# A change to a kernel

A Trainium2 kernel in raw Bass. Each change is traced through the code before it is run; then its result is given, and at the end why.

## The inputs

From the reference program:

~~~python
D_MODEL = 1024
BATCH = 1
SEQ = 256
DEPTH = 2
N_MEM = 256
EPS = 1e-6
A_WIDTH = 512
CONV_WIDTH = 3
POOL_WINDOWS = (2, 4, 8, 16)
POOL_GROUP = 128
B_WIDTH = 512
C_HEADS = 8
C_LATENT = 128
C_HEAD_DIM = 64
IDX_HEADS = 8
IDX_DIM = 64
DSA_TOPK_MAX = 256
Q_BLOCK = 128
REL_BUCKETS = 32
REL_MAX_DIST = 128
D_HEADS = 4
D_KEY = 128
D_VAL = 128
CHUNK = 64
X_HEADS = 4
X_HEAD_DIM = 256
N_KEYS = 128
N_EXPERTS = 16384
PEER_HEADS = 8
PEER_QDIM = 256
PEER_HALF = 128
PEER_TOPK = 16
PEER_BLOCK = 128
EVEN_SPLITS = (512, 512, 512, 512)
ODD_SPLITS = (1024, 128, 512, 64, 8, 512, 512, 512, 512)
EVEN_IN = 2048
ODD_IN = 3784
MIX_WIDTH = 1024
BLOCK = 128
MLA_HEADS = 8
MLA_Q_LORA = 256
MLA_KV_LORA = 128
MLA_NOPE = 64
MLA_ROPE = 32
MLA_V = 64
ROPE_BASE = 10000.0
DIL_HEADS = 8
DIL_HEAD_DIM = 64
DIL_PATTERNS = ((128, 1), (512, 4), (2048, 16))
SWA_Q_HEADS = 16
SWA_KV_HEADS = 2
SWA_HEAD_DIM = 64
SWA_WINDOW = 128
D_FF = -(-8 * D_MODEL // (3 * 256)) * 256
N_ODD = DEPTH // 2
def setup_inputs(seed=0):
    out = dict(first_inputs(seed))
    for name, value in second_inputs(seed + 1).items():
        if name != "x":
            out[name + "_2"] = value
    return out
def setup_inputs(seed=0):
    import zlib
    import numpy as np
    out = dict(_drawn_inputs(seed))
    spreads = {}
    factors = {'even_pool_scale': 2.901,
     'odd_kv_norm': 8.0,
     'odd_hg_norm': 6.684,
     'mem_norm': 5.988,
     'xattn_norm': 7.456,
     'peer_norm': 4.487,
     'e_q_norm_2': 7.498,
     'e_kv_norm_2': 4.002,
     'ffn_norm_2': 2.745,
     'o_sinks_2': 3.558}
    for name, (base, spread) in spreads.items():
        noise = np.random.default_rng([zlib.crc32(name.encode()), seed]).standard_normal(out[name].shape)
        drawn = base * np.exp(spread * noise) if base else spread * noise
        out[name] = __import__('jax').numpy.asarray(drawn.astype(out[name].dtype))
    for name, factor in factors.items():
        out[name] = (out[name] * factor).astype(out[name].dtype)
    return out
~~~

## The kernel

This version passes the check below. Parts that the changes do not touch are left out, as marked.

~~~python
from contextlib import ExitStack
import concourse.bass as bass
from concourse import mybir
import numpy as np
P = 128
T = 256
NT = T // P
D = 1024
DC = D // P
EPS = 1e-6
BLK = 1024
SLOTS = 2
# ... lines 13 to 17 left out
HIGH = 3.3e38
# ... lines 19 to 23 left out
D_FF = 2816
FC = D_FF // P
# ... lines 26 to 43 left out
NORMS = [("mix0", DC, "mix_norm", 0), ("mem", DC, "mem_norm", 0), ("x0", DC, "xattn_norm", 0),
         ("peer0", DC, "peer_norm", 0), ("mix1", DC, "mix_norm", 8), ("x1", DC, "xattn_norm", 8),
         ("peer1", DC, "peer_norm", 8), ("final", DC, "final_norm", 0), ("mix2", DC, "attn_norm_2", 0),
         ("ffn0", DC, "ffn_norm_2", 0), ("mix3", DC, "attn_norm_2", 8), ("ffn1", DC, "ffn_norm_2", 8),
         ("final2", DC, "final_norm_2", 0)]
NORM_NO = {n[0]: i for i, n in enumerate(NORMS)}
GATHERED = [n[0] for n in NORMS if n[0] not in ("mix0", "mem", "x0")]
GATHERS = DC - 2
ADDS = {"mix0": "even_out", "x0": "x0o", "peer0": None, "mix1": "odd_out", "x1": "x1o", "peer1": None,
        "mix2": "e_out", "ffn0": "ffn0d", "mix3": "o_out", "ffn1": "ffn1d"}
# ... lines 54 to 60 left out
POOLED = AHEAD + 3
# ... lines 62 to 71 stand in the diff
            for b in range(per):
                blocks.append(((name, m, b), (name, m)))
# ... lines 74 to 82 left out
        for tt in range(NT):
            for half in range(2):
                g((kind, "OT", tt, half), "both")
    def norm(name):
        g(("norm", name), "act")
# ... lines 88 to 109 left out
        for b, ms in enumerate(PEER_MS):
# ... lines 111 to 119 left out
        for tt in range(NT):
# ... lines 121 to 136 left out
        g(("pool", j), "both")
# ... lines 138 to 144 stand in the diff
            blocks.append((("odd_in", m, 0), ("odd_in", m)))
# ... lines 146 to 148 left out
                g(("level", lv, half), "dve")
# ... lines 150 to 158 stand in the diff
    odd_in(IK)
    for tt in range(NT):
# ... lines 161 to 200 left out
    for tt in range(NT):
# ... lines 202 to 213 left out
    for tt in range(NT):
# ... lines 215 to 232 left out
    for tt in range(NT):
# ... lines 234 to 241 left out
def build_stacks(nc, x, mem, vecs, cst, w_stream, iw_w, sinks, rel_bias, c_cnt, c_neg, c_masks, c_bucket,
                 c_rope, c_dil, c_swa, out):
    groups, blocks = plan_groups()
    NO = {key: n for n, (key, _) in enumerate(groups)}
    BNO = {key: n for n, (key, _) in enumerate(blocks)}
    reader = ["dve" if r == "both" else r for _, r in groups]
# ... lines 248 to 253 left out
    bank_of, before, holder, turn = [], [], {}, 0
    for n, (key, _) in enumerate(groups):
        turned = ("peer0turned", "peer1turned")
# ... lines 257 to 262 left out
    with ExitStack() as ctx:
        def sb(name, shape, dt=F32):
            return ctx.enter_context(nc.sbuf_tensor(name, shape, dt))
        def sem(name):
            return ctx.enter_context(nc.semaphore(name))
        def stage(*wanted):
            with ExitStack() as scope:
                held = [scope.enter_context(nc.sbuf_tensor(name, [P] + list(shape), dt)) for name, shape, dt in wanted]
                return [t[tuple([slice(None)] * (len(w[1]) + 1))] for t, w in zip(held, wanted)]
# ... lines 272 to 276 left out
        _, memH, memL = stage(("mem_before", [MEM0], F32), ("memH", [DC, T], F32R), ("memL", [DC, T], F32R))
        _, att_L, att_P, att_PT, att_O, att_OTH, att_OTL = stage(
            ("att_before", [ATT0], F32), ("att_L", [DEEP, 258], F32), ("att_P", [DEEP, 258], F32),
            ("att_PT", [DEEP, 256], F32), ("att_O", [2, 1024], F32), ("att_OTH", [8, 256], F32R),
            ("att_OTL", [8, 256], F32R))
# ... lines 282 to 290 left out
        _, rel_bucket, rel_rows = stage(("rel_before", [MEM0 - 1024], F32), ("rel_bucket", [512], F32),
                                        ("rel_rows", [512], F32))
        x_k, x_v, x_q = stage(("x_k", [8, 256], F32), ("x_v", [2, 1024], F32), ("x_q", [8, 256], F32))
        pr_qH, pr_qL, pr_s, pr_w, pr_v, pr_i, pr_if, pr_c, pr_cw, pr_eq, pr_m, x1_k, x1_v = stage(
            ("pr_qH", [16, 256], F32R), ("pr_qL", [16, 256], F32R), ("pr_s", [2, 16, 128], F32),
# ... lines 296 to 301 stand in the diff
            od_yH, od_yL, od_neg, od_rel, od_sc, hg_A, hg_f, hg_QL0, hg_QL1, hg_KL0, hg_KL1, hg_dq, hg_dk, \
            hg_dq1, hg_dk1, hg_mask, hg_S, hg_X = stage(
# ... lines 304 to 316 left out
        ml_cq, ml_ckv, ml_kr, ml_qB, ml_kB, ml_vB, ml_nH, ml_nL, ml_q, ml_k, ml_vA, ml_rope, ml_t, ml_neg, \
            ml_dil, ml_nf = stage(
                ("ml_cq", [2, 256], F32), ("ml_ckv", [256], F32), ("ml_kr", [2, 256], F32), ("ml_qB", [4, 256], F32),
                ("ml_kB", [4, 256], F32), ("ml_vB", [2, 512], F32),
                ("ml_nH", [3, 256], F32R), ("ml_nL", [3, 256], F32R), ("ml_q", [8, 256], F32),
# ... lines 322 to 331 stand in the diff
        act_in, wgtH, wgtL = stage(("act_in", [4, T], F32), ("wgtH", [2, T], F32R), ("wgtL", [2, T], F32R))
        sb("shared", [P, DC * T])
        hnH, hnL = sb("hnH", [P, DC, T], F32R), sb("hnL", [P, DC, T], F32R)
# ... lines 335 to 337 left out
        root_sb = act_out[:, 0, :]
# ... lines 339 to 344 left out
        small = sb("small", [P, 96])
        eps = small[:, 80:81]
# ... lines 347 to 350 left out
        relb_dram = nc.dram_tensor("relb_rows", [P, 8, 512], F32, kind="Internal").ap()
# ... lines 352 to 356 left out
        hn, memn, pr_q, wgt = (hnH, hnL), (memH, memL), (pr_qH, pr_qL), (wgtH, wgtL)
        ident, ones, iota = con[:, 0:128], con[:, 128:256], con[:, 256:384]
        def V(name, c):
            return vec[:, VOFF[name] + c:VOFF[name] + c + 1]
# ... lines 361 to 365 left out
        group_done = sem("group_done")
        read_by = {"act": sem("read_by_act"), "dve": sem("read_by_dve")}
# ... lines 368 to 371 left out
        values, highs = sem("values"), sem("highs")
        sq_done, hn_done, gathered = sem("sq_done"), sem("hn_done"), sem("squares_gathered")
# ... lines 374 to 384 left out
        act_parked = [sem(f"act_parked{i}") for i in range(2)]
        act_back = [sem(f"act_back{i}") for i in range(4)]
        act_sums, dve_sums = sem("act_sums"), sem("dve_sums")
        bucket_in, table_out, rows_out = [sem(n) for n in ("bucket_in", "rel_table_out", "relb_rows_out")]
        lb_max, lb_exp = sem("lb_max"), sem("lb_exp")
        hg_sig, hg_ln, hg_diff, hg_exp, hg_prod = [sem(n) for n in ("hg_sig", "hg_ln", "hg_diff", "hg_exp", "hg_prod")]
        ho_sq_s, silu_s, hg_y = sem("ho_squares"), sem("hg_silu"), sem("hg_y")
        ckv_sq_s, ckvn_s, rel_used = sem("ckv_sq"), sem("ckvn"), sem("rel_used")
# ... lines 393 to 398 stand in the diff
        def last_read(b):
# ... lines 400 to 407 left out
        def split_high(eng, b, i=0):
# ... lines 409 to 423 left out
        def split_low(eng, b, i=0):
# ... lines 425 to 432 left out
        def feed(eng, n):
            if id(eng) not in fed:
                return
            nxt, split, own = fed[id(eng)]
            while nxt < len(blocks) and (nxt < NBUF or last_read(nxt - NBUF) < n):
                if own(nxt):
# ... lines 439 to 450 stand in the diff
        for kind in ("x0", "dsa", "x1", "mla", "swa"):
# ... lines 452 to 456 left out
        X_SCALE = 256 ** -0.5
# ... lines 458 to 469 left out
        def probs_done(eng, kind, j):
            if kind in ("x0", "x1"):
                read_of(eng, (kind, "S", j))
            else:
                feed(eng, NO[(kind, "S", j)])
# ... lines 475 to 483 stand in the diff
            npairs = len(blocks) // 2
# ... lines 485 to 575 left out
        def _(pe):
            at = [0]
            stands = [0]
            def bank(key):
                n = NO[key]
                assert n == at[0], (key, n, at[0])
                at[0] += 1
                reused(n)
                return psum[bank_of[n]]
# ... lines 585 to 600 left out
            def norm(name, parts, ready, base):
                ps = bank(name)
                for c, part in enumerate(parts):
# ... lines 604 to 626 stand in the diff
                            first(k)
                        last = product(ps[0:width, 0:T], both(blk, FULL, slice(k * width, (k + 1) * width)),
# ... lines 629 to 644 stand in the diff
                for k in range(DC):
                    rhs = both(w(wkeys[k // per]), FULL, slice(k % per * cols, (k % per + 1) * cols))
                    for tt, ps in enumerate(held, first):
                        last = product(ps[:, 0:cols], both(src, FULL, k, slice(tt * P, (tt + 1) * P)), rhs,
                                       k == 0, k == DC - 1)
                        if k == DC - 1:
                            last.then_inc(group_done, 1)
# ... lines 652 to 710 left out
            def cross(l):
                x = f"x{l}"
# ... lines 713 to 721 stand in the diff
# ... lines 722 to 726 left out
# ... lines 727 to 735 stand in the diff
                            ps = bank((p + "s", tt, b, f))
# ... lines 737 to 741 left out
                            last.then_inc(group_done, 1)
# ... lines 743 to 814 left out
                for half in range(2):
                    for by in (act_sums, dve_sums):
                        pe.wait_ge(by, 2 * l + half + 1)
                    for c in range(4 * half, 4 * half + 4):
                        ps = bank((p + "turned", c))
                        for tt in range(NT):
                            last = pe.transpose(ps[:, tt * P:(tt + 1) * P], sums[:, tt, c * P:(c + 1) * P], ident)
# ... lines 822 to 831 stand in the diff
                            normed(f, k)
                        last = product(ps[:, 0:T], both(blk, FULL, slice(k * P, (k + 1) * P)), both(hn, FULL, k),
                                       k == 0, k == DC - 1)
                        if k == DC - 1:
                            last.then_inc(group_done, 1)
# ... lines 837 to 863 left out
            def level(*lvs):
                for lv in lvs:
# ... lines 866 to 869 left out
                    for half in range(2):
# ... lines 871 to 875 left out
                        last.then_inc(group_done, 1)
            def scores(tt):
                for hd in range(8):
                    r = slice(64 * (hd % 2), 64 * (hd % 2) + 64)
                    ps = bank(("is", tt, hd))
                    pe.matmul(ps[:, 0:T], od_iq[r, hd // 2, tt * P:(tt + 1) * P], od_ik[r, :],
# ... lines 882 to 891 stand in the diff
                last = pe.transpose(ps[:, s * P:(s + 1) * P], od_ckvn[:, s * P:(s + 1) * P], ident)
            last.then_inc(group_done, 1)
# ... lines 894 to 994 left out
# ... lines 995 to 1002 stand in the diff
            attention("swa", lambda hd: [half_rows(sw_q, hd % 8, hd // 8)],
                      lambda hd: [sw_k[64 * (hd // 8):64 * (hd // 8) + 64, :]],
                      lambda hd, s: sw_v[:, s, (hd // 8) * 64:(hd // 8 + 1) * 64])
# ... lines 1006 to 1011 left out
        def _(act):
# ... lines 1013 to 1018 left out
            def take(key):
                assert reader[NO[key]] == "act" and rank[NO[key]] == reads[0] + 1, key
                reads[0] += 1
                return filled(act, key)
            def root(key, n, dst=root_sb):
                if key[0] == "norm" and key[1] not in ("mem", "x0"):
                    assert rank[NO[key]] == reads[0] + 1, key
                    reads[0] += 1
                    act.wait_ge(group_done, NO[key] + 1)
                    ps = psum[bank_of[NO[key]]]
                else:
                    ps = take(key)
                act.activation(dst, ps[:, 0:T], ACT.Sqrt, bias=eps,
                               scale=1.0 / n).then_inc(read_by["act"], 1)
            def high(dst, src, key=None):
                if key:
                    read_of(act, key)
                else:
                    splits[0] += 1
                    act.wait_ge(values, splits[0])
                act.activation(dst, src, ACT.Copy).then_inc(highs, 1)
            def high_of(key, dst, scale=1.0, src=lambda ps: ps[:, 0:T]):
                ps = filled(act, key)
                act.activation(dst, src(ps), ACT.Copy, scale=scale).then_inc(bank_high, 1)
            def squares(name):
# ... lines 1044 to 1050 stand in the diff
                        act.wait_ge(x_in, 16)
# ... lines 1052 to 1065 stand in the diff
                            feed(act, NO[("norm", name)] + 1)
            def copy(key, dst, rows=P, cols=T, scale=1.0):
                ps = take(key)
                act.activation(dst, ps[0:rows, 0:cols], ACT.Copy, scale=scale).then_inc(read_by["act"], 1)
            def attention(kind):
# ... lines 1071 to 1107 left out
                for tt in range(NT):
                    for half in range(2):
                        high_of((kind, "OT", tt, half), att_OTH[:, half * 4:half * 4 + 4, tt * P:(tt + 1) * P],
                                src=lambda ps: ps[:, :].rearrange("p (a b) -> p a b", a=4))
            def cross(l):
                x = f"x{l}"
                if l == 0:
                    for m in range(8):
                        copy((x + "k", m), x_k[:, m, :])
                    squares(x)
# ... lines 1118 to 1134 stand in the diff
                                 pr_s[:, tt, 8 * b + 4 * f:8 * b + 4 * f + 4, :].rearrange("p a b -> p (a b)"), cols=512)
# ... lines 1136 to 1217 left out
                        split_high(act, b0 + N_KEYS + 3 + c)
# ... lines 1219 to 1224 stand in the diff
                                   ACT.Copy).then_inc(act_sums, 1)
            def ffn(l):
# ... lines 1227 to 1239 stand in the diff
            act.activation(lbv[:, 8:16], lbv[:, 0:8], ACT.Exp).then_inc(lb_exp, 1)
            act.wait_ge(zero_done, 2)
            ps = take(("relb",))
            act.activation(rel_rows[0:8], ps[0:8, :], ACT.Copy).then_inc(read_by["act"], 1)
            for m in range(16):
                dst = ev_pv[:, m, 16:272] if m < 4 else (ev_u, ev_c, ev_b)[(m - 4) % 3][:, (m - 4) // 3, :]
# ... lines 1246 to 1259 left out
            def odd_in(*ms):
                for m in ms:
                    copy(("odd_in", m), od[m])
# ... lines 1263 to 1269 left out
            def scores(tt):
                for hd in range(8):
                    ps = take(("is", tt, hd))
                    i = tt * 8 + hd
                    if i >= 2:
# ... lines 1275 to 1291 stand in the diff
            odd_in(IQ[1], IQ[2])
# ... lines 1293 to 1349 left out
            for tt in range(NT):
                copy(("va", tt), ml_vA[:, tt, :], cols=512)
# ... lines 1352 to 1361 stand in the diff
            assert reads[0] == seen["act"]
        @block.vector
        def _(dve):
            links, reads, splits = [0], [0], [0]
            fed[id(dve)] = [0, split_low, lambda b: not any(b in r for r in pools)]
            def link(ins):
# ... lines 1368 to 1377 stand in the diff
            def low(dst, src, part):
                splits[0] += 1
                dve.wait_ge(highs, splits[0])
                return dve.tensor_tensor(dst, src, part.bitcast(F32), ALU.subtract)
            def low_of(key, dst, part, src=lambda ps: ps[:, 0:T]):
# ... lines 1383 to 1388 stand in the diff
                dst = h if name == "final" else sq
                H, L = (memH, memL) if name == "mem" else hn
                whole = name in ("final", "final2")
# ... lines 1392 to 1402 stand in the diff
                        if name == "final":
                            gather("mix2", c - 1)
                    if c and not whole:
                        low(L[:, c - 1, :], sq[:, c - 1, :], H[:, c - 1, :]).then_inc(hn_done, 1)
            def gather(name, c):
                if name in GATHERED and 0 < c < DC - 1:
                    done = GATHERS * GATHERED.index(name) + c - 1
                    dve.wait_ge(sq_done, DC * NORM_NO[name] + c + 1)
                    dve.wait_ge(gathered, done)
                    dve.tensor_tensor(sq[:, 0, :], sq[:, 0, :], sq[:, c, :], ALU.add).then_inc(gathered, 1)
            def add(name, nxt):
                for m in range(DC):
# ... lines 1415 to 1420 stand in the diff
                hv = ATT_V[kind]
                for i in range(len(items) + ATT_LAG_O):
                    if i < len(items):
# ... lines 1424 to 1427 left out
                        scale = att_scale(kind, hd)
# ... lines 1429 to 1433 left out
                        else:
                            ps = take((kind, "S", i))
                            L = att_L[:, i % DEEP, :]
# ... lines 1437 to 1464 left out
            def peer(l):
# ... lines 1466 to 1468 left out
                def top16(vals, idx, src, work, n):
# ... lines 1470 to 1478 left out
                    link(last)
# ... lines 1480 to 1487 stand in the diff
                            tt, hp = q // 2, slice(4 * (q % 2), 4 * (q % 2) + 4)
# ... lines 1489 to 1574 left out
                for half in range(2):
# ... lines 1576 to 1601 stand in the diff
                add(f, "final2" if l else "mix3")
# ... lines 1603 to 1644 left out
            for j in range(4):
                ps = take(("pool", j))
                dve.wait_ge(bank_high, both_no[("pool", j)] + 1)
                dve.scalar_tensor_tensor(ycatL[:, 4 + j, :], ps[:, 0:T], V("even_pool_scale", j),
                                         ycatH[:, 4 + j, :].bitcast(F32), ALU.mult,
                                         ALU.subtract).then_inc(read_by["dve"], 1)
            add("mix0", "x0")
# ... lines 1652 to 1660 stand in the diff
                last = dve.tensor_scalar(hg_f[:, hd * T:(hd + 1) * T], hg_f[:, hd * T:(hd + 1) * T],
# ... lines 1662 to 1666 left out
            dve.wait_ge(hg_ln, 1)
# ... lines 1668 to 1673 stand in the diff
# ... lines 1674 to 1800 left out
            for hd in range(8):
                for s in range(2):
                    ps = take(("uq", hd, s))
                    dve.tensor_tensor(ml_t[r, s, :], ps[r, 0:T], ml_rope[r, s, :], ALU.mult).then_inc(read_by["dve"], 1)
                dve.wait_ge(read_by["dve"], reads[0])
# ... lines 1806 to 1808 left out
# ... lines 1809 to 1814 stand in the diff
            add("mix3", "ffn1")
# ... lines 1816 to 1854 left out
    def cut(wt, cols, width=P):
# ... lines 1856 to 1872 left out
    groups, blocks = plan_groups()
    out = np.zeros((len(blocks), P, BLK), np.float32)
    for n, (key, _) in enumerate(blocks):
# ... lines 1876 to 1882 left out
        elif name in ("x0k", "x1k"):
            b = chunk(a["xattn_wkv"][int(name[1])], m)
        elif name in ("x0v", "x1v"):
            wv = a["xattn_wkv"][int(name[1])][:, D + m * 512:D + (m + 1) * 512]
            b = cut(wv[key[2] * 256:(key[2] + 1) * 256], slice(None))
        elif name in ("x0q", "x1q"):
            b = chunk(a["xattn_wq"][int(name[1])], m)
        elif name in ("x0o", "x1o"):
            b = chunk(a["xattn_wo"][int(name[1])], m)
        elif name in ("peer0q", "peer1q"):
            b = chunk(a["peer_wq"][int(name[4])], m)
        elif name in ("peer0key", "peer1key"):
            keys = a["peer_keys"][int(name[4])].reshape(16, P, P)[8 * m:8 * m + 8]
            b = keys.transpose(2, 0, 1).reshape(P, -1)
        elif name in ("peer0u", "peer1u"):
            u = a["peer_u"][int(name[4])][m * P:(m + 1) * P]
            b = u.reshape(P, DC, P).transpose(2, 1, 0).reshape(P, -1)
        elif name in ("peer0v", "peer1v"):
# ... lines 1901 to 1931 left out
        elif name in ("ffn0gu", "ffn1gu"):
            b = chunk(a["f_w_gate_up_2"][int(name[3])], key[2] * FC + m)
        elif name in ("ffn0d", "ffn1d"):
# ... lines 1935 to 1977 left out
~~~

## The check

Each version is built for the chip and then run in the instruction-level simulator with its race detector on. The run must end, and the outputs must be finite and agree with the reference within bounds. A version can fail by a data race, a semaphore race, a deadlock, NaN or inf, wrong values, a read of memory that it has not written, or a refusal by the build. The simulator fills memory that was never written with NaN and refuses most reads of bytes that still belong to an earlier tile. The race detector takes semaphore waits and drains, with what follows from them, as order. Queue order serves between TensorE's matmuls and transposes, except in the row-tile case below; on another engine it does not order a compute instruction's write after an earlier compute instruction's read, whatever the distance. It also counts as data races, when nothing orders them, two engines on one PSUM bank and 32-partition quadrant, reads included; two matmuls from different row tiles of one tiling mode into one bank and quadrant; and two Pool instructions in which different Q7 cores both read or both write the same 16 partitions, the cores being counted from each operand's start partition. A wait on an engine's compute instruction covers its earlier compute instructions. Most reads of SBUF or PSUM bytes last written under another tensor's name are refused, padding included.

## Change 1, to the kernel above

~~~diff
--- before.py
+++ after.py
@@ -62,10 +62,17 @@
 LEAD = 3
 PEER_MS = range(9), range(9, 16)
 CKV, IK, IQ, HQ, HF, HG = 8, 9, range(10, 14), range(14, 18), range(18, 22), range(22, 26)
+RAW = {"peer0": [("peer0q", m) for m in range(LEAD)], "peer1": [("peer1q", m) for m in range(LEAD)],
+       "mix1": [("odd_in", m) for m in (CKV, *HF)], "x1": [("x1q", m) for m in range(8)],
+       "mix3": [("swa_in", m) for m in range(9)],
+       "ffn0": [("ffn0gu", m, s) for m in range(FC) for s in range(2)],
+       "ffn1": [("ffn1gu", m, s) for m in range(FC) for s in range(2)]}
+RAW_KEYS = {key for keys in RAW.values() for key in keys}
+REWRITTEN = ["peer0", "mix1", "peer1"]
 def plan_groups():
     groups, blocks = [], []
     def g(key, reader):
-        groups.append((key, reader))
+        groups.append((key, "dve" if key in RAW_KEYS else reader))
     def lin(name, n, reader, per=1):
         for m in range(n):
             g((name, m), reader)
@@ -138,7 +145,6 @@
     lin("even_out", 8, "dve")
     cross(0)
     peer(0)
-    norm("mix1")
     def odd_in(*ms):
         for m in ms:
             g(("odd_in", m), "act")
@@ -150,9 +156,11 @@
     def scores(tt):
         for h in range(8):
             g(("is", tt, h), "act")
-    odd_in(CKV, *HF)
+    odd_in(CKV, *HF[0:2])
+    norm("mix1")
+    odd_in(*HF[2:4], *HQ[0:2])
     g(("ckv_sq",), "act")
-    odd_in(*HQ)
+    odd_in(*HQ[2:4])
     g(("ckvT",), "act")
     odd_in(*IQ)
     levels(1)
@@ -296,6 +304,7 @@
             ("pr_w", [16, 128], F32), ("pr_v", [2, 16, 16], F32), ("pr_i", [2, 16, 16], F32),
             ("pr_if", [2, 16, 16], F32), ("pr_c", [8, 256], F32), ("pr_cw", [8, 256], F32), ("pr_eq", [2048], F32),
             ("pr_m", [14, 8, 16], F32), ("x1_k", [2, 256], F32), ("x1_v", [2, 512], F32))
+        pr_raw = pr_eq[:, 0:LEAD * T].rearrange("p (a b) -> p a b", a=LEAD)
         pr_tv, pr_px, pr_pa, pr_pb, pr_paf, pr_pbf = [pr_m[:, k] for k in range(6)]
         pr_e, pr_g, pr_i1, pr_i2 = [[pr_m[:, 6 + 2 * k], pr_m[:, 7 + 2 * k]] for k in range(4)]
         od_q, od_ckv, od_ik, od_iq, od_hq, od_hf, od_hg, od_hi, od_ckvn, od_ckvT, od_iw, od_sel, od_relb, \
@@ -322,10 +331,12 @@
                 ("ml_k", [8, 256], F32), ("ml_vA", [2, 512], F32), ("ml_rope", [2, 256], F32),
                 ("ml_t", [2, 256], F32), ("ml_neg", [2, 256], F32), ("ml_dil", [16, 256], F32),
                 ("ml_nf", [3, 256], F32))
-        sw_q, sw_k, sw_v, sw_bias = stage(("sw_q", [8, 256], F32), ("sw_k", [256], F32), ("sw_v", [2, 128], F32),
-                                          ("sw_bias", [32, 256], F32))
-        ff_s, ff_f, ff_aH, ff_aL = stage(("ff_s", [2, 256], F32), ("ff_f", [2, 256], F32),
-                                         ("ff_aH", [FC, 256], F32R), ("ff_aL", [FC, 256], F32R))
+        sw_q, sw_k, sw_v, sw_bias, sw_own = stage(
+            ("sw_q", [8, 256], F32), ("sw_k", [256], F32), ("sw_v", [2, 128], F32), ("sw_bias", [32, 256], F32),
+            ("sw_own", [2, 128], F32))
+        ff_s, ff_f, ff_g, ff_u, ff_aH, ff_aL = stage(
+            ("ff_s", [2, 256], F32), ("ff_f", [2, 256], F32), ("ff_g", [2, 256], F32), ("ff_u", [2, 256], F32),
+            ("ff_aH", [FC, 256], F32R), ("ff_aL", [FC, 256], F32R))
         sb("arena", [P, 32768])
         (sq,) = stage(("sq", [DC, T], F32))
         (onehot,) = stage(("onehot", [16, P], F32))
@@ -393,6 +404,9 @@
         cq_sq_s, mla_n, mla_qk, ff_low = sem("cq_sq"), sem("mla_normed"), sem("mla_qk"), sem("ff_low")
         sinks_turned = sem("sinks_turned")
         eps_set, sink_set = sem("eps_set"), sem("sink_set")
+        raw_q = sem("unnormed_queries_low")
+        raw_low, raw_read = sem("unnormed_low"), sem("unnormed_chunk_read")
+        silu_made, acts_made, own_roots = [sem(n) for n in ("ffn_silu_made", "ffn_acts_made", "roots_by_token")]
         out_done, ffd_done, rows_done = sem("out_done"), sem("ffn_down_block_done"), sem("row_block_done")
         def freed_by(b):
             return blocks[b][1]
@@ -439,12 +453,14 @@
                     split(eng, nxt)
                 nxt += 1
             fed[id(eng)][0] = nxt
-        def read_of(eng, key):
+        def read_of(eng, key, feeding=True):
             n = NO[key]
-            feed(eng, n)
+            if feeding:
+                feed(eng, n)
             eng.wait_ge(read_by[reader[n]], rank[n])
-        def filled(eng, key):
-            feed(eng, NO[key])
+        def filled(eng, key, feeding=True):
+            if feeding:
+                feed(eng, NO[key])
             eng.wait_ge(group_done, NO[key] + 1)
             return psum[bank_of[NO[key]]]
         att_base, probs_base, _b, _q = {}, {}, 0, 0
@@ -475,9 +491,19 @@
                 eng.wait_ge(att_probs, probs_base[kind] + j + 1)
         def added(eng, name, c=DC - 1):
             if name in ("peer0", "peer1"):
-                read_of(eng, (name + "turned", c))
+                read_of(eng, (name + "turned", c), eng is not act_engine)
             else:
                 read_of(eng, (ADDS[name], c))
+        act_engine = nc.scalar
+        def follows(name):
+            adds = {"final": "peer1", "final2": "ffn1"}.get(name)
+            order = list(ADDS)
+            return adds or order[order.index(name) - 1]
+        def rewrite_after(eng, name, c):
+            if c < DC - 1:
+                eng.wait_ge(raw_read, (DC - 1) * REWRITTEN.index(name) + c + 1)
+            else:
+                eng.wait_ge(group_done, NO[RAW[name][-1]] + 1)
         block = ctx.enter_context(nc.Block())
         @block.sync
         def _(sp):
@@ -604,23 +630,34 @@
                     pe.wait_ge(ready, base + c + 1)
                     last = pe.matmul(ps[:, 0:T], ones, part, start=(c == 0), stop=(c == len(parts) - 1))
                 last.then_inc(group_done, 1)
+            def sums_of(name, ps):
+                pe.wait_ge(gathered, GATHERS * (GATHERED.index(name) + 1))
+                pe.matmul(ps[:, 0:T], ones, sq[:, 0, :], start=True, stop=False)
+                pe.wait_ge(sq_done, DC * NORM_NO[name] + DC)
+                pe.matmul(ps[:, 0:T], ones, sq[:, DC - 1, :], start=False, stop=True).then_inc(group_done, 1)
             def rms(name):
-                i = NORM_NO[name]
                 if name in GATHERED:
-                    ps = bank(("norm", name))
-                    pe.wait_ge(gathered, GATHERS * (GATHERED.index(name) + 1))
-                    pe.matmul(ps[:, 0:T], ones, sq[:, 0, :], start=True, stop=False)
-                    pe.wait_ge(sq_done, DC * i + DC)
-                    pe.matmul(ps[:, 0:T], ones, sq[:, DC - 1, :], start=False, stop=True).then_inc(group_done, 1)
+                    sums_of(name, bank(("norm", name)))
                     return
-                norm(("norm", name), [sq[:, c, :] for c in range(DC)], sq_done, DC * i)
+                norm(("norm", name), [sq[:, c, :] for c in range(DC)], sq_done, DC * NORM_NO[name])
+            def raw_ready(name, k):
+                if name in REWRITTEN:
+                    pe.wait_ge(raw_low, DC * REWRITTEN.index(name) + k + 1)
+                else:
+                    normed(name, k)
+            def chunk_read(name, key, k, last):
+                if name in REWRITTEN and key == RAW[name][-1] and k < DC - 1:
+                    last.then_inc(raw_read, 1)
             def normed(name, c):
                 pe.wait_ge(hn_done, DC * NORM_NO[name] + c + 1)
-            def lin(name, ms, src, nk=DC, per=1, width=P, rows=T, first=None, ready=None):
+            def lin(name, ms, src, nk=DC, per=1, width=P, rows=T, first=None, ready=None, norm_of=None):
                 ms = list(ms)
                 lead = ms[0:LEAD] if first is not None else []
+                summed = bank(("norm", norm_of)) if lead and norm_of and norm_of != "mix1" else None
                 held = [bank((name, m)) for m in lead]
                 for k in range(nk if lead else 0):
+                    if summed is not None and k == 2:
+                        sums_of(norm_of, summed)
                     for m, ps in zip(lead, held):
                         blk = w((name, m, 0))
                         if m == lead[0]:
@@ -629,16 +666,20 @@
                                        both(src, FULL, k), k == 0, k == nk - 1)
                         if k == nk - 1:
                             last.then_inc(group_done, 1)
+                        chunk_read(norm_of, (name, m), k, last)
+                if norm_of == "mix1":
+                    rms("mix1")
                 for m in ms[len(lead):]:
                     ps = bank((name, m))
                     for k in range(nk):
                         blk = w((name, m, k // 8))
-                        if ready and m == ms[0]:
+                        if ready and m == ms[len(lead)]:
                             ready(k)
                         last = product(ps[0:width, 0:T], both(blk, FULL, slice(k % 8 * width, (k % 8 + 1) * width)),
                                        both(src, FULL, k), k == 0, k == nk - 1)
                         if nk > DC and k in (7, 15):
                             last.then_inc(ffd_done, 1)
+                        chunk_read(norm_of, (name, m), k, last)
                     last.then_inc(group_done, 1)
             def token_major(keys, wkeys, src, cols=512, first=0):
                 held, per = [bank(key) for key in keys], DC // len(wkeys)
@@ -713,9 +754,7 @@
                 if l == 0:
                     normed("mem", DC - 1)
                     keys_values(0)
-                else:
-                    rms(x)
-                lin(x + "q", range(8), hn, first=lambda k: normed(x, k))
+                lin(x + "q", range(8), hn, first=lambda k: normed(x, k), norm_of=x if l else None)
                 if l:
                     pe.wait_ge(kv_back_in, 32)
                 spin(6)
@@ -727,9 +766,12 @@
                 lin(x + "o", range(8), (att_OTH, att_OTL))
             def peer(l):
                 p = f"peer{l}"
-                rms(p)
                 for b in range(2):
-                    lin(p + "q", PEER_MS[b], hn, first=(lambda k: normed(p, k)) if b == 0 else None)
+                    if b == 0:
+                        lin(p + "q", PEER_MS[0], hn, first=lambda k: raw_ready(p, k), ready=lambda k: normed(p, k),
+                            norm_of=p)
+                    else:
+                        lin(p + "q", PEER_MS[1], hn)
                     read_of(pe, (p + "q", 8 * b + 7))
                     for tt in range(NT):
                         for f in range(2):
@@ -822,10 +864,12 @@
                         last.then_inc(group_done, 1)
             def ffn(l):
                 f = f"ffn{l}"
-                rms(f)
                 pairs = [(m, s) for m in range(FC) for s in range(2)]
+                summed = bank(("norm", f))
                 held = [bank((f + "gu", m, s)) for m, s in pairs[0:LEAD]]
                 for k in range(DC):
+                    if k == 2:
+                        sums_of(f, summed)
                     for (m, s), ps in zip(pairs, held):
                         blk = w((f + "gu", m, s))
                         if (m, s) == (0, 0):
@@ -882,10 +926,10 @@
                               start=True, stop=True).then_inc(group_done, 1)
             def gate_rows(tt):
                 token_major([("hi", tt)], [("hi", kp) for kp in range(4)], hn, first=tt)
-            rms("mix1")
-            lin("odd_in", [CKV, *HF], hn, first=lambda k: normed("mix1", k))
+            lin("odd_in", [CKV, *HF], hn, first=lambda k: raw_ready("mix1", k), norm_of="mix1")
+            lin("odd_in", HQ[0:2], hn, ready=lambda k: normed("mix1", k))
             norm(("ckv_sq",), [sq[:, 0, :]], ckv_sq_s, 0)
-            lin("odd_in", HQ, hn)
+            lin("odd_in", HQ[2:4], hn)
             ps = bank(("ckvT",))
             pe.wait_ge(ckvn_s, 1)
             for s in range(2):
@@ -995,8 +1039,7 @@
             read_of(pe, ("mla", "OT", NT - 1, 1))
             lin("e_out", range(8), (att_OTH, att_OTL))
             ffn(0)
-            rms("mix3")
-            lin("swa_in", range(9), hn, first=lambda k: normed("mix3", k))
+            lin("swa_in", range(9), hn, first=lambda k: normed("mix3", k), norm_of="mix3")
             token_major([("sv", tt) for tt in range(NT)], [("sv",)], hn, cols=128)
             spin(6)
             read_of(pe, ("sv", 1))
@@ -1044,7 +1087,10 @@
                 i = NORM_NO[name]
                 src = mem_raw if name == "mem" else h
                 act.activation(small[:, 81:82], eps, ACT.Sqrt)
+                _, _, gain, col = NORMS[i]
                 for c in range(DC):
+                    if i >= NORM_NO["x0"] and ADDS.get(follows(name)) and c < DC - 1 if name != "mix2" else False:
+                        feed(act, NO[(ADDS[follows(name)], c)] + 1)
                     if name == "mem":
                         act.wait_ge(mem_in, 16)
                     elif name == "mix0":
@@ -1052,14 +1098,28 @@
                     elif name == "mix2":
                         act.wait_ge(hn_done, DC * NORM_NO["final"] + c + 1)
                     else:
-                        adds = {"final": "peer1", "final2": "ffn1"}.get(name)
-                        order = list(ADDS)
-                        added(act, adds or order[order.index(name) - 1], c)
+                        added(act, follows(name), c)
                     if i and c == 0 and name != "mix2":
                         act.wait_ge(hn_done, DC * i)
                     act.activation(sq[:, c, :], src[:, c, :], ACT.Square).then_inc(sq_done, 1)
+                    if name in RAW:
+                        act.activation(hnH[:, c, :], h[:, c, :], ACT.Copy, scale=V(gain, col + c)).then_inc(highs, 1)
+                if name in RAW:
+                    feed(act, NO[RAW[name][0]])
+                if name == "mix1":
+                    feed(act, NO[RAW[name][0]] + 1)
                 root(("norm", name), D)
-                if name not in ("final", "final2"):
+                if name in REWRITTEN:
+                    for c in range(DC):
+                        splits[0] += 1
+                        act.wait_ge(values, splits[0])
+                        rewrite_after(act, name, c)
+                        act.activation(hnH[:, c, :], sq[:, c, :], ACT.Copy).then_inc(highs, 1)
+                        if name == "mix1" and c in (2, 5):
+                            feed(act, NO[RAW[name][c // 2]] + 1)
+                        if name != "mix1" and c == 6:
+                            feed(act, NO[RAW[name][0]] + 1)
+                elif name not in ("final", "final2") and name not in RAW:
                     for c in range(DC):
                         high((memH if name == "mem" else hnH)[:, c, :], sq[:, c, :])
                         if c == 1:
@@ -1118,17 +1178,20 @@
                     for hh in range(2):
                         for tt in range(NT):
                             copy((x + "v", hh, tt), x_v[:, tt, hh * 512:(hh + 1) * 512], cols=512)
+                    for m in range(8):
+                        copy((x + "q", m), x_q[:, m, :], scale=X_SCALE)
                 else:
                     squares(x)
-                for m in range(8):
-                    copy((x + "q", m), x_q[:, m, :], scale=X_SCALE)
                 attention(x)
             def peer(l):
                 p = f"peer{l}"
                 squares(p)
                 for b in range(2):
                     for m in PEER_MS[b]:
-                        high_of((p + "q", m), pr_q[0][:, m, :])
+                        if m < LEAD:
+                            high(pr_q[0][:, m, :], pr_raw[:, m, :], (p + "q", m))
+                        else:
+                            high_of((p + "q", m), pr_q[0][:, m, :])
                     for tt in range(NT):
                         for f in range(2):
                             copy((p + "s", tt, b, f),
@@ -1219,6 +1282,7 @@
                 for b in range(b0 + 2 * N_KEYS, b0 + 2 * N_KEYS + 3):
                     split_high(act, b)
                 fed[id(act)][0] = b0 + 2 * N_KEYS + 3
+                act.activation(small[:, 83:84], eps, ACT.Sqrt)
                 act.wait_ge(v_done, (l + 1) * N_KEYS)
                 for half in range(2):
                     act.activation(sums[:, 0, half * 512:(half + 1) * 512], psacc[half][:, :],
@@ -1227,13 +1291,15 @@
                 f = f"ffn{l}"
                 squares(f)
                 for m in range(FC):
-                    ps = take((f + "gu", m, 0))
-                    if m >= 2:
-                        read_of(act, (f + "gu", m - 2, 1))
-                    act.activation(ff_s[:, m % 2, :], ps[:, 0:T], ACT.Silu).then_inc(read_by["act"], 1)
+                    read_of(act, (f + "gu", m, 0))
+                    act.activation(ff_s[:, m % 2, :], ff_g[:, m % 2, :], ACT.Silu).then_inc(silu_made, 1)
                     if m:
-                        high(ff_aH[:, m - 1, :], ff_f[:, (m - 1) % 2, :], (f + "gu", m - 1, 1))
-                high(ff_aH[:, FC - 1, :], ff_f[:, (FC - 1) % 2, :], (f + "gu", FC - 1, 1))
+                        feed(act, NO[(f + "gu", m - 1, 1)])
+                        act.wait_ge(acts_made, l * FC + m)
+                        act.activation(ff_aH[:, m - 1, :], ff_f[:, (m - 1) % 2, :], ACT.Copy).then_inc(highs, 1)
+                feed(act, NO[(f + "gu", FC - 1, 1)])
+                act.wait_ge(acts_made, (l + 1) * FC)
+                act.activation(ff_aH[:, FC - 1, :], ff_f[:, (FC - 1) % 2, :], ACT.Copy).then_inc(highs, 1)
             act.wait_ge(eps_set, 1)
             squares("mix0")
             act.wait_ge(lb_max, 1)
@@ -1275,17 +1341,16 @@
                         act.wait_ge(rel_used, i - 1)
                     act.activation(od_rel[:, i % 2, :], ps[:, 0:T], ACT.Relu,
                                    scale=64 ** -0.5).then_inc(read_by["act"], 1)
-            odd_in(CKV)
-            act.wait_ge(read_by["act"], reads[0])
+            read_of(act, ("odd_in", CKV))
             act.activation(sq[:, 0, :], od_ckv, ACT.Square).then_inc(ckv_sq_s, 1)
-            odd_in(*HF)
-            root(("ckv_sq",), 128)
-            act.wait_ge(read_by["act"], reads[0])
+            read_of(act, ("odd_in", HF[3]))
             act.activation(hg_f.rearrange("p (a b) -> p a b", a=4), od_hf, ACT.Sigmoid).then_inc(hg_sig, 1)
             odd_in(HQ[0])
             act.wait_ge(hg_prod, 1)
             act.activation(hg_f, hg_f, ACT.Ln).then_inc(hg_ln, 1)
-            odd_in(*HQ[1:4])
+            odd_in(HQ[1])
+            root(("ckv_sq",), 128)
+            odd_in(*HQ[2:4])
             copy(("ckvT",), od_ckvT.rearrange("p a b -> p (a b)"))
             odd_in(IQ[0])
             decays(2)
@@ -1352,10 +1417,9 @@
             attention("mla")
             ffn(0)
             squares("mix3")
-            for m in range(9):
-                copy(("swa_in", m), sw_q[:, m, :] if m < 8 else sw_k)
+            act.wait_ge(own_roots, NT)
             for tt in range(NT):
-                copy(("sv", tt), sw_v[:, tt, :], cols=P)
+                copy(("sv", tt), sw_v[:, tt, :], cols=P, scale=small[:, 48 + tt:49 + tt])
             attention("swa")
             ffn(1)
             squares("final2")
@@ -1368,10 +1432,10 @@
                 links[0] += 1
                 ins.then_inc(chain_v, 1)
                 dve.wait_ge(chain_v, links[0])
-            def take(key):
+            def take(key, feeding=True):
                 assert reader[NO[key]] == "dve" and rank[NO[key]] == reads[0] + 1, key
                 reads[0] += 1
-                return filled(dve, key)
+                return filled(dve, key, feeding)
             def root(key, dst=root_sb):
                 read_of(dve, key)
                 link(dve.reciprocal(dst, dst))
@@ -1383,6 +1447,17 @@
                 ps = take(key)
                 dve.wait_ge(bank_high, both_no[key] + 1)
                 dve.tensor_tensor(dst, src(ps), part.bitcast(F32), ALU.subtract).then_inc(read_by["dve"], 1)
+            def scaled(key, dst, scale=1.0):
+                ps = take(key)
+                return dve.scalar_tensor_tensor(dst, ps[:, 0:T], scale, root_sb, ALU.mult, ALU.mult)
+            def raw_lower(name, c):
+                if name in RAW and c >= 0:
+                    _, _, gain, col = NORMS[NORM_NO[name]]
+                    splits[0] += 1
+                    dve.wait_ge(highs, splits[0])
+                    dve.scalar_tensor_tensor(hnL[:, c, :], h[:, c, :], V(gain, col + c), hnH[:, c, :].bitcast(F32),
+                                             ALU.mult, ALU.subtract).then_inc(
+                                                 raw_low if name in REWRITTEN else hn_done, 1)
             def rms(name):
                 _, _, gain, col = NORMS[NORM_NO[name]]
                 src = mem_raw if name == "mem" else h
@@ -1392,11 +1467,21 @@
                 n = NO[("norm", name)]
                 if name in ("mem", "x0"):
                     feed(dve, n)
+                if name in RAW:
+                    feed(dve, NO[RAW[name][0]])
+                if name == "mix1":
+                    feed(dve, NO[RAW[name][0]] + 1)
                 dve.wait_ge(read_by["act"], rank[n])
                 link(dve.reciprocal(root_sb, root_sb))
+                if name in RAW and name not in REWRITTEN:
+                    return
                 for c in range(DC + 1):
-                    if c == 3:
+                    if c == 3 and name not in RAW:
                         feed(dve, n + 1)
+                    if name == "mix1" and c in (3, 6):
+                        feed(dve, NO[RAW[name][(c - 1) // 2]] + 1)
+                    if name in REWRITTEN and name != "mix1" and c == 7:
+                        feed(dve, NO[RAW[name][0]] + 1)
                     if c < DC:
                         dve.scalar_tensor_tensor(dst[:, c, :], src[:, c, :], V(gain, col + c), root_sb,
                                                  ALU.mult, ALU.mult).then_inc(hn_done if whole else values, 1)
@@ -1415,6 +1500,8 @@
                     ps = take((ADDS[name], m))
                     dve.tensor_tensor(h[:, m, :], h[:, m, :], ps[:, 0:T], ALU.add).then_inc(read_by["dve"], 1)
                     gather(nxt, m - 1)
+                    raw_lower(nxt, m - 1)
+                raw_lower(nxt, DC - 1)
             def attention(kind):
                 items = attention_items(kind)
                 base = att_base[kind]
@@ -1480,8 +1567,13 @@
                     for q in range(n):
                         last = dve.max_index(idx[:, q, 8:16], vals[:, q, 8:16], work[:, q, :])
                     link(last)
+                for m in range(LEAD):
+                    scaled((p + "q", m), pr_raw[:, m, :]).then_inc(read_by["dve"], 1)
+                for m in range(LEAD):
+                    low(pr_q[1][:, m, :], pr_raw[:, m, :], pr_q[0][:, m, :]).then_inc(raw_q, 1)
+                dve.wait_ge(raw_q, LEAD * (l + 1))
                 for b in range(2):
-                    for m in range(8 * b, 8 * b + 8):
+                    for m in range(8 * b or LEAD, 8 * b + 8):
                         low_of((p + "q", m), pr_q[1][:, m, :], pr_q[0][:, m, :])
                         if b and m % 2 == 1:
                             q = (m - 9) // 2
@@ -1576,26 +1668,36 @@
                     dve.tensor_copy(sums[:, 1, half * 512:(half + 1) * 512], psacc[2 + half][:, :]).then_inc(dve_sums, 1)
                 dve.wait_ge(h_back_in, 16 * (l + 1))
                 for c in range(DC):
-                    ps = take((p + "turned", c))
+                    ps = take((p + "turned", c), False)
                     dve.tensor_tensor(h[:, c, :], h_back[:, c, :], ps[:, 0:T], ALU.add).then_inc(read_by["dve"], 1)
                     gather("final" if l else "mix1", c - 1)
+                    raw_lower("final" if l else "mix1", c - 1)
+                raw_lower("final" if l else "mix1", DC - 1)
             def cross(l):
                 x = f"x{l}"
                 rms(x)
                 if l == 0:
                     dve.wait_ge(table_out, 16)
+                else:
+                    for m in range(8):
+                        scaled((x + "q", m), x_q[:, m, :], X_SCALE).then_inc(read_by["dve"], 1)
                 attention(x)
                 add(x, f"peer{l}")
             def ffn(l):
                 f = f"ffn{l}"
                 rms(f)
+                def gate(m):
+                    ps = take((f + "gu", m, 0))
+                    dve.tensor_tensor(ff_g[:, m % 2, :], ps[:, 0:T], root_sb, ALU.mult).then_inc(read_by["dve"], 1)
                 for m in range(FC):
-                    read_of(dve, (f + "gu", m, 0))
-                    ps = take((f + "gu", m, 1))
+                    gate(m)
+                    scaled((f + "gu", m, 1), ff_u[:, m % 2, :]).then_inc(read_by["dve"], 1)
+                    dve.wait_ge(read_by["dve"], reads[0])
+                    dve.wait_ge(silu_made, l * FC + m + 1)
                     if m >= 2:
                         dve.wait_ge(ff_low, l * FC + m - 1)
-                    dve.tensor_tensor(ff_f[:, m % 2, :], ff_s[:, m % 2, :], ps[:, 0:T],
-                                      ALU.mult).then_inc(read_by["dve"], 1)
+                    dve.tensor_tensor(ff_f[:, m % 2, :], ff_s[:, m % 2, :], ff_u[:, m % 2, :],
+                                      ALU.mult).then_inc(acts_made, 1)
                     if m:
                         low(ff_aL[:, m - 1, :], ff_f[:, (m - 1) % 2, :], ff_aH[:, m - 1, :]).then_inc(ff_low, 1)
                 low(ff_aL[:, FC - 1, :], ff_f[:, (FC - 1) % 2, :], ff_aH[:, FC - 1, :]).then_inc(ff_low, 1)
@@ -1652,9 +1754,9 @@
             cross(0)
             peer(0)
             rms("mix1")
-            root(("ckv_sq",))
-            dve.scalar_tensor_tensor(od_ckvn, od_ckv, V("odd_kv_norm", 0), root_sb, ALU.mult,
-                                     ALU.mult).then_inc(ckvn_s, 1)
+            scaled(("odd_in", CKV), od_ckv).then_inc(read_by["dve"], 1)
+            for hd in range(4):
+                scaled(("odd_in", HF[hd]), od_hf[:, hd, :]).then_inc(read_by["dve"], 1)
             dve.wait_ge(odd_in_s, 32)
             dve.wait_ge(hg_sig, 1)
             for hd in range(4):
@@ -1668,6 +1770,9 @@
             hg_ones = hg_KL[1]
             dve.wait_ge(zero_done, 7)
             link(dve.tensor_tensor_scan(hg_A, hg_ones, hg_f, 0.0, ALU.mult, ALU.add))
+            root(("ckv_sq",))
+            dve.scalar_tensor_tensor(od_ckvn, od_ckv, V("odd_kv_norm", 0), root_sb, ALU.mult,
+                                     ALU.mult).then_inc(ckvn_s, 1)
             qf, kf = od_hq.rearrange("p a b -> p (a b)"), hg_k.rearrange("p a b -> p (a b)")
             A3, q3, k3 = [b.rearrange("p (h o s) -> p h o s", o=2, s=P) for b in (hg_A, qf, kf)]
             def halves(buf, odd, s):
@@ -1809,6 +1914,11 @@
             add("mix2", "ffn0")
             ffn(0)
             rms("mix3")
+            for tt in range(NT):
+                dve.tensor_tensor_reduce(sw_own[:, tt, :], root_sb[:, tt * P:(tt + 1) * P], ident, 1.0, 0.0, ALU.mult,
+                                         ALU.max, small[:, 48 + tt:49 + tt]).then_inc(own_roots, 1)
+            for m in range(9):
+                scaled(("swa_in", m), sw_q[:, m, :] if m < 8 else sw_k).then_inc(read_by["dve"], 1)
             dve.wait_ge(sw_in, 16)
             dve.wait_ge(sinks_turned, 1)
             attention("swa")
~~~

### Trace

**Step 1. Inventory.**
- `RAW`, `RAW_KEYS`, `REWRITTEN`: the listed groups become DVE-read, `("swa_in", 0..8)` and `("x1q", 0..7)` among them.
- Plan: `("norm","mix1")` moves behind CKV, HF0, HF1; `ckv_sq` moves behind HQ1.
- Buffers: `pr_raw` (inside `pr_eq`), `sw_own`, `ff_g`, `ff_u`. Semaphores: `raw_q`, `raw_low`, `raw_read`, `silu_made`, `acts_made`, `own_roots`.
- Helpers: `feeding` flags, `follows`, `rewrite_after`.
- PE: `sums_of` issued at `k == 2`; `raw_ready`, `chunk_read`; new `lin` arguments; `rms` calls dropped in `cross`, `peer`, `ffn`, mix1 and mix3.
- ACT: `squares` writes the raw `hnH`, rewritten for three norms; x1q, swa_in, CKV and HF copies removed; ffn's silu reads `ff_g`; `sv` copied with scale `small[:, 48+tt]`; table-warming write to `small[:, 83:84]`.
- DVE: `scaled`, `raw_lower`, `gate`; x1q, swa_in, CKV and HF evacuated here.

**Step 2. PE group order in peer and mix1.** `bank` asserts `n == at[0]`. For peer0, `summed = bank(("norm", norm_of))` comes first, then q0, q1, q2, then 3 to 8. For mix1 the lead is CKV, HF0, HF1, then `rms("mix1")`, HF2, HF3, HQ0, HQ1, `ckv_sq`, HQ2, HQ3. The plan gives `odd_in(CKV, *HF[0:2])`, norm, `odd_in(*HF[2:4], *HQ[0:2])`, `ckv_sq`, `odd_in(*HQ[2:4])`. The orders agree. In the peer case `sums_of` increments `group_done` at k=2, ahead of q0 at k=7, so the count keeps the plan's order.

**Step 3. Can the rewrite of `hnH`/`hnL` overtake PE's raw read?** ACT calls `rewrite_after(act, name, c)` before the Copy. For mix1, index 1, chunk 0 waits `raw_read` ≥ 7·1+0+1 = 8; chunk 6 waits 14. PE increments at HF3, the last raw key, for k=0..6, and chunk 7 uses `group_done` of HF3. DVE's `low` into `hnL` waits for `highs` from that Copy, so both halves are ordered. The peer counts are 1..7 and 15..21, in execution order. This closes.

**Step 4. `values` and `highs` counts.** Each RAW chunk adds one ACT `highs` increment in `squares` and one DVE `splits` step in `raw_lower`. Each rewritten chunk adds one `values`, one `highs` and one `low`. Non-rewritten RAW norms return from `rms` before producing values, and ACT skips its high loop by `name not in RAW`. `hn_done` still rises by 8 per norm, since `raw_lower` increments it for x1, mix3, ffn0 and ffn1. The counts match.

**Step 5. Deadlock between PE and the sums?** PE at k=2 waits for `gathered`, and then for all eight squares. Those need the preceding adds, whose PE groups are already issued. DVE's `raw_lower(m-1)` waits for ACT's chunk m-1, which needs DVE's already issued add m-1. No cycle appears in the printed lines.

**Step 6. `pr_raw`.** DVE writes three slabs through `scaled`; ACT's `high` waits via `read_of`; DVE's `low` waits for `highs`. PE waits for q7, a later DVE instruction behind `dve.wait_ge(raw_q, LEAD * (l + 1))`, so the low halves of 0 to 2 are covered.

**Step 7. FFN ring of two.** Trip m=0: DVE writes `ff_g[0]` and `ff_u[0]`; ACT waits, makes silu (count 1); DVE waits for 1 and makes `ff_f[0]`. Trip m=2: `ff_g[0]` was read by silu 0, already waited for by DVE. `ff_u[0]` was read by act 0; DVE's `low` in trip 1 waited for `highs`, which followed `acts_made` ≥ 1. `ff_s[0]` is rewritten by ACT after its trip-1 wait on `acts_made` ≥ 1. The last trip, m=21, is the same with the tail `high`. It closes.

**Step 8. `root_sb` lifetime in mix1.** ACT's `root(("ckv_sq",), 128)` overwrites it, but ACT earlier passed `read_of(act, ("odd_in", HF[3]))`, after the last `scaled` reader. DVE's `od_ckvn` follows its own `root`, which waits for ACT. It closes.

**Step 9. `sv` scale.** `tensor_tensor_reduce` of `root_sb` with `ident` and max leaves token t's root in partition t. ACT has `act.wait_ge(own_roots, NT)` before `copy(("sv", tt), ...)`. Whether columns 48 and 49 have another user is in left-out lines.

**Step 10. Who orders PE's swa attention after the writes of `sw_q` and `sw_k`?** Before the change, ACT copied swa_in 0 to 8 and then sv, so PE's `read_of(pe, ("sv", 1))` covered every one of these writes. Now the writes are DVE's: `scaled(("swa_in", m), sw_q[:, m, :] if m < 8 else sw_k).then_inc(read_by["dve"], 1)`. PE's lines run `lin("swa_in"...)`, `token_major([("sv", tt)...])`, `spin(6)`, `read_of(pe, ("sv", 1))`, `attention("swa", ...)`, with no gap in the line numbers. The reader of `sv` is still ACT, so the wait is on `read_by["act"]`. ACT's sv copies wait for `own_roots` ≥ 2, and DVE issues both of those increments before swa_in 0. Nothing there covers m=0..8.

**Step 11. Could bank reuse supply the order?** Groups run sw0..sw8, sv0, sv1, S0. S0 of head 0 reads `sw_q` chunk 0 and `sw_k`, which is m=8. In `ffn`, a norm bank and three gu banks are held together, so at least four banks are in use. In a plain turn, S0 takes the bank of the group 4 to 8 places back: sw7 with four banks, sw3 with eight. A wait for sw7's or sw3's reader does not cover sw8. The allocator's lines are left out.

**Step 12. Could weight splits supply it?** DVE's low split of the sv block orders PE's sv after DVE's issue up to that split. The feed inside `take(("swa_in", 8))` precedes the scaled write of `sw_k`; with more than one block slot, the sv block is split by then. `spin(6)` adds time, but no wait for sw8. PE's `attention` body is left out, but the callers place the operand wait in front of it. In `cross`, the corresponding wait for x1q falls in left-out lines 722 to 726.

**Step 13. Weighing.** The counts, rewrites, ring buffers and group order hold. The fault is the moved evacuation of swa_in without a matching PE wait: DVE's write of `sw_k` and PE's read of it in S0 have no semaphore between them. The Trainium skill's overview says the engines are independent processors that meet only through semaphores, so the spin's time does not help. The forecast is a data race on SBUF, even if the timing usually lets DVE finish first; an unseen wait inside `attention` is the remaining doubt.

Verdict before the run: it fails with a data race (chance of passing: 9 in 100).

### Result

The version deadlocked.

~~~text
DeadlockException: Deadlock detected!
simulate(): machine quiescent with 23 timeline(s) still parked — deadlock:
  core 0 I-15278: parked on SemWait { wait: SyncWait { sync_type: semaphore, id: 112, ant_name: Some("hn_done"), wait_mode: sem_ge_imm, wait_value: Some(60), wait_reg: None }, receive_overhead_ns: 8 }
  core 0 I-19961: parked on SemWait { wait: SyncWait { sync_type: semaphore, id: 106, ant_name: Some("w_high"), wait_mode: sem_ge_imm, wait_value: Some(680), wait_reg: None }, receive_overhead_ns: 7 }
[cut]
~~~

## Trying a fix

The first parked wait is `hn_done` at 60. `final` is norm 7, and 8 * 7 + 3 + 1 = 60, so it is ACT in `squares("mix2")` at chunk 3. It waits for DVE's chunk 3 of `final`. DVE reaches `feed(dve, n + 1)` at `c == 3` just before that chunk; the `w_high` wait at 680 is likely this feed waiting for ACT's high split. The rest is cut.
The change makes `added` pass `eng is not act_engine`, so ACT no longer feeds at the `peer1turned` groups, and `squares("final")` and early `squares("mix2")` replace it with nothing.
ACT must feed as far before chunk 3. Feeding right after the root of `final` is too early: DVE's `gather("mix2", 1)` needs ACT's square 1 before DVE feeds.
Separately, step 10 names the missing order for `sw_q` and `sw_k`; a PE wait supplies it.

~~~diff
--- before.py
+++ after.py
@@ -1043,4 +1043,5 @@
             token_major([("sv", tt) for tt in range(NT)], [("sv",)], hn, cols=128)
             spin(6)
+            read_of(pe, ("swa_in", 8))
             read_of(pe, ("sv", 1))
             attention("swa", lambda hd: [half_rows(sw_q, hd % 8, hd // 8)],
@@ -1097,4 +1098,6 @@
                         act.wait_ge(x_in, 16)
                     elif name == "mix2":
+                        if c == 3:
+                            feed(act, NO[("norm", "final")] + 1)
                         act.wait_ge(hn_done, DC * NORM_NO["final"] + c + 1)
                     else:
~~~

ACT and DVE now feed to the same group at the same chunk, so each high split has its low partner running beside it, and squares 0 to 2 of `mix2` are already issued for the gathers. The blocks fed depend only on groups PE has finished. The PE wait adds order and no count. Remaining risks are the left-out split waits, a later feed mismatch, and another user of columns 48 and 49 of `small`. Chance of passing: 70 in 100.

The patched version passed the check.

The run confirms that ACT's feed before chunk 3 cures the deadlock; the patched version was not run on a chip. It gives up no part of the change. The `swa_in` wait closes an order missing from the printed lines, but was not tested alone. That the `w_high` wait is DVE's rests on the left-out lines of `split_low` and on this cure. The try's "is too early" is not shown: the gather waits for square 1, but whether a feed after the root would stall rests on left-out lines.

## Why change 1 failed

The rule comes from the code: apart from the direct `split_high` calls in ACT's `peer`, ACT's splits are issued where ACT's own code calls `feed`. A split that DVE's feed needs must stand in ACT's program before any wait on what DVE signals after that feed. Before the change, `added(act, ...)` reached `read_of`, which fed ACT at each `turned` group. A chip would hang too: the Trainium skill's page on debugging hangs lists unsatisfiable semaphore waits as a cause.

The trace in hindsight. Step 1 listed "`feeding` flags" but no step visited them. Step 5 asked about deadlock only between PE and the sums and ended "No cycle appears in the printed lines", taking it for granted that ACT still issued every split DVE would wait for. Listing ACT's feeds for `final` would have shown none left after `peer`: `added` no longer feeds, `ADDS.get("peer1")` is None, `final` is outside `RAW`, and `root` bypasses `take`.

Steps 10 to 13 found a different omission: no printed wait orders PE's read of `sw_k` after DVE's write. The patched version adds `read_of(pe, ("swa_in", 8))`, which supplies it. Whether the check would have reported a race there is not known, since the first run stopped earlier and no run left this wait out once the deadlock was cured. Step 13's forecast of the result was wrong, because `final` precedes `swa` and the cycle comes first.

To carry over. When a change switches off a helper's side effect on one engine, such as `feeding`, list that engine's remaining `feed` calls and direct splits beside each of the partner's feeds. Check that they supply every split the partner's feed needs before the engine waits on anything the partner signals after that feed.
